# A change to a kernel

A Trainium2 kernel in Tile. Each change is traced through the code before it is run; then its result is given, and at the end why.

## The inputs

From the reference program:

~~~python
D_MODEL = 1024
BATCH = 1
SEQ = 1024
DEPTH = 1
HEAD_DIM = 64
N_SWA_HEADS = 8
N_SWA_KV = 2
WINDOW = 128
BLOCK = 128
N_DSA_HEADS = 4
N_IDX_HEADS = 4
IDX_DIM = 64
TOPK_MAX = 256
N_MEM_HEADS = 4
MEM_LEN = 256
N_BRANCH = 3
D_FF = 4 * D_MODEL
ROPE_THETA = 10000.0
EPS = 1e-6
SWA_WIDTH = N_SWA_HEADS * HEAD_DIM
SWA_KV_WIDTH = N_SWA_KV * HEAD_DIM
DSA_WIDTH = N_DSA_HEADS * HEAD_DIM
MEM_WIDTH = N_MEM_HEADS * HEAD_DIM
IN_SPLITS = (SWA_WIDTH, SWA_KV_WIDTH, SWA_KV_WIDTH,
             DSA_WIDTH, HEAD_DIM, HEAD_DIM,
             N_IDX_HEADS * IDX_DIM, IDX_DIM, N_IDX_HEADS,
             MEM_WIDTH, N_BRANCH * D_MODEL)
D_IN = sum(IN_SPLITS)
kernel_name = "hybrid_swa_dsa_memory_gated_block"
_drawn_inputs = setup_inputs
def setup_inputs(seed: int = 0) -> dict:
    key = jax.random.key(seed)
    ks = jax.random.split(key, 20)
    f32 = jnp.float32
    def nrm(k, shape, scale):
        return jax.random.normal(k, shape, f32) * scale
    def gain(k, shape):
        return 1.0 + 0.02 * jax.random.normal(k, shape, f32)
    return {
        "x": nrm(ks[0], (BATCH, SEQ, D_MODEL), 1.0),
        "mem": nrm(ks[1], (BATCH, MEM_LEN, D_MODEL), 1.0),
        "positions": jnp.broadcast_to(jnp.arange(SEQ, dtype=jnp.int32)[None], (BATCH, SEQ)),
        "g_mix": gain(ks[2], (DEPTH, D_MODEL)),
        "w_in": nrm(ks[3], (DEPTH, D_MODEL, D_IN), D_MODEL ** -0.5),
        "b_gate": nrm(ks[4], (DEPTH, N_BRANCH * D_MODEL), 0.01),
        "sinks": nrm(ks[5], (DEPTH, N_SWA_HEADS), 0.5),
        "g_mem": gain(ks[6], (DEPTH, D_MODEL)),
        "w_mem_kv": nrm(ks[7], (DEPTH, D_MODEL, 2 * MEM_WIDTH), D_MODEL ** -0.5),
        "w_proj_swa": nrm(ks[8], (DEPTH, SWA_WIDTH, D_MODEL), SWA_WIDTH ** -0.5),
        "w_proj_dsa": nrm(ks[9], (DEPTH, DSA_WIDTH, D_MODEL), DSA_WIDTH ** -0.5),
        "w_proj_mem": nrm(ks[10], (DEPTH, MEM_WIDTH, D_MODEL), MEM_WIDTH ** -0.5),
        "w_out": nrm(ks[11], (DEPTH, D_MODEL, D_MODEL), D_MODEL ** -0.5),
        "g_mlp": gain(ks[12], (DEPTH, D_MODEL)),
        "w_mlp_in": nrm(ks[13], (DEPTH, D_MODEL, D_FF), D_MODEL ** -0.5),
        "w_mlp_out": nrm(ks[14], (DEPTH, D_FF, D_MODEL), D_FF ** -0.5),
        "g_final": gain(ks[15], (D_MODEL,)),
    }
def setup_inputs(seed=0):
    import zlib
    import numpy as np
    out = dict(_drawn_inputs(seed))
    spreads = {}
    factors = {'g_mix': 6.439,
     'b_gate': 33.252,
     'sinks': 64.0,
     'g_mem': 8.0,
     'g_mlp': 9.455,
     'g_final': 8.06}
    for name, (base, spread) in spreads.items():
        noise = np.random.default_rng([zlib.crc32(name.encode()), seed]).standard_normal(out[name].shape)
        drawn = base * np.exp(spread * noise) if base else spread * noise
        out[name] = __import__('jax').numpy.asarray(drawn.astype(out[name].dtype))
    for name, factor in factors.items():
        out[name] = (out[name] * factor).astype(out[name].dtype)
    return out
~~~

## The kernel

This version passes the check below. Parts that the changes do not touch are left out, as marked.

~~~python
import math
from contextlib import ExitStack, contextmanager
import numpy as np
import concourse.bass as bass
import concourse.tile as tile
from concourse import mybir
from concourse._compat import with_exitstack
from concourse.masks import make_identity
F32 = mybir.dt.float32
F32R = mybir.dt.float32r
BF16 = mybir.dt.bfloat16
I32 = mybir.dt.int32
# ... lines 13 to 17 left out
P = 128
D = 1024
S = 1024
NT = S // P
KT = D // P
HD = 64
MEM = 256
TOPK = 256
EPS = 1e-6
DFF = 4096
# ... lines 28 to 33 stand in the diff
def _two_pi_parts():
    two_pi = 2.0 * math.pi
    c1 = 6.28125
    c2 = float(np.float32(np.round((two_pi - c1) * 2 ** 21) / 2 ** 21))
    c3 = float(np.float32(two_pi - c1 - c2))
    return c1, c2, c3
@with_exitstack
def kernel_body(
    ctx: ExitStack,
    tc: tile.TileContext,
    x, mem, positions, g_mix, w_in, b_gate, sinks, g_mem, w_mem_kv,
    w_proj_swa, w_proj_dsa, w_proj_mem, w_out, g_mlp, w_mlp_in, w_mlp_out,
    g_final, inv_freq, out,
):
    nc = tc.nc
    x, mem, out = x[0], mem[0], out[0]
# ... lines 50 to 56 stand in the diff
        keep = tc.cur_priority
        tc.cur_priority = bands[name]
        yield
        bands[name] = tc.cur_priority
        tc.cur_priority = keep
    tc.cur_priority = bands["main"]
    dram = ctx.enter_context(tc.tile_pool(name="dram", bufs=1, space=DRAM))
    o_d = [dram.tile([2, P, S], F32, name=f"o_d{i}") for i in range(4)]
    g_d = [dram.tile([P, S], F32, name=f"g_d{i}") for i in range(3 * KT)]
    base = ctx.enter_context(tc.tile_pool(name="base", bufs=1))
    ident = base.tile([P, P], F32, name="ident")
    make_identity(nc, ident)
    def act_copy(o, i):
        nc.scalar.activation(o, i, AF.Copy)
    def big_tiles(pool, nm):
# ... lines 72 to 90 stand in the diff
        y = pool.tile([P, n], F32, tag="nr_y", name=f"y_{nm}")
        t = pool.tile([P, n], F32, tag="nr_t", name=f"t_{nm}")
        nc.vector.tensor_scalar(v, ss, 1.0 / D, EPS, op0=ALU.mult, op1=ALU.add)
        nc.vector.tensor_scalar(hv, v, -0.5, None, op0=ALU.mult)
        yi = y.bitcast(I32)
        nc.vector.tensor_scalar(yi, v.bitcast(I32), 1, None, op0=ALU.arith_shift_right)
        nc.vector.tensor_scalar(yi, yi, -1.0, float(0x5F3759DF), op0=ALU.mult, op1=ALU.add)
        for _ in range(3):
            nc.vector.tensor_tensor(t, y, y, op=ALU.mult)
            nc.vector.tensor_tensor(t, t, hv, op=ALU.mult)
            nc.vector.scalar_tensor_tensor(y, t, 1.5, y, op0=ALU.add, op1=ALU.mult)
        return y
    def mm3(ps, st_hi, st_lo, mv_hi, mv_lo, first, last):
        nc.tensor.matmul(ps, st_lo, mv_hi, start=first, stop=False)
        nc.tensor.matmul(ps, st_hi, mv_lo, start=False, stop=False)
        nc.tensor.matmul(ps, st_hi, mv_hi, start=False, stop=last)
    bigA = ctx.enter_context(tc.tile_pool(name="bigA", bufs=1, side="right", reuse_waits="tile"))
    hT_hi, hT_lo = big_tiles(bigA, "hT")
    ctxA = ExitStack()
    A = ctxA.enter_context(tc.tile_pool(name="A", bufs=1, side="right", reuse_waits="tile"))
    ctxA2 = ExitStack()
    A2 = ctxA2.enter_context(tc.tile_pool(name="A2", bufs=1, reuse_waits="tile"))
# ... lines 113 to 121 stand in the diff
        return psA.tile([P, 512], F32, tag="mm", name=f"mm_{nm}", bufs=1)
    def gt_bank(nm):
        return psA.tile([P, 512], F32, tag="gt", name=f"gt_{nm}", bufs=2)
    def p_tile(shape, nm, dt=F32):
        return A.tile(shape, dt, tag="P", name=f"P_{nm}", bufs=4)
    def norm_transpose(src, g, groups, dst_hi, dst_lo, nm, x_tile):
        t0 = 0
        for group in groups:
            xs, ss = [], A2.tile([P, group], F32, tag="n_ss", name=f"ss_{nm}{t0}", bufs=2)
            for j in range(group):
# ... lines 132 to 138 stand in the diff
            for j in range(group):
                t = t0 + j
                xt = xs[j]
                nc.vector.scalar_tensor_tensor(xt, xt, r[:, j:j + 1], g, op0=ALU.mult, op1=ALU.mult)
                for half in range(2):
                    tp = tr_bank(f"{nm}{t}{half}")
                    for k in range(4):
                        nc.tensor.transpose(tp[:, k * P:(k + 1) * P],
                                            xt[:, (4 * half + k) * P:(4 * half + k + 1) * P], ident)
                    tpv = tp.rearrange("p (k c) -> p k c", k=4)
                    hi = dst_hi[:, 4 * half:4 * half + 4, t * P:(t + 1) * P]
                    lo = dst_lo[:, 4 * half:4 * half + 4, t * P:(t + 1) * P]
                    act_copy(hi, tpv)
# ... lines 152 to 172 left out
    bgate = A2.tile([P, 24], F32, name="bgate")
# ... lines 174 to 192 left out
    for c in _two_pi_parts():
        nc.vector.scalar_tensor_tensor(ang, kk, -c, ang, op0=ALU.mult, op1=ALU.add)
    nc.vector.tensor_scalar(ang, ang, 3.1415925, -3.1415925, op0=ALU.min, op1=ALU.max)
    nc.scalar.activation(ropeS[:, :, 1, :], ang, AF.Sin)
    nc.vector.tensor_scalar(ropeS[:, :, 0, :], ropeS[:, :, 1, :], -1.0, None, op0=ALU.mult)
    nc.scalar.activation(kk, ang, AF.Abs)
    nc.vector.tensor_scalar(kk, kk, -1.0, math.pi / 2, op0=ALU.mult, op1=ALU.add)
    nc.scalar.activation(ropeC, kk, AF.Sin)
    def load_chunk(src, pieces, ncols, nm, prio="w"):
        chunk = []
        for kp in range(KT // 2):
            srcs, c0 = [], 0
            for (c, n) in pieces:
                srcs.append(((slice(None), slice(None), slice(c0, c0 + n)),
# ... lines 207 to 213 stand in the diff
        ps = mm_bank(nm)[:, :ncols]
        for k in range(KT):
            hi, lo = chunk[k // 2]
            sl = slice(t * P, (t + 1) * P)
            mm3(ps, lhs_hi[:, k, sl], lhs_lo[:, k, sl], hi[:, k % 2, :], lo[:, k % 2, :],
                k == 0, k == KT - 1)
        xs = A2.tile([P, ncols], F32, tag="xs", name=f"xs_{nm}", bufs=2)
        act_copy(xs, ps)
# ... lines 222 to 228 stand in the diff
        nc.vector.tensor_tensor(a, v, cb, op=ALU.mult)
        nc.gpsimd.tensor_tensor(b, v[:, :, ::-1, :], sb, op=ALU.mult)
# ... lines 231 to 237 stand in the diff
        for h in range(4):
            nc.tensor.transpose(tp[:, h * P:(h + 1) * P],
                                qs[:, h].rearrange("p a c -> p (a c)").bitcast(F32), ident)
        qT = A.tile([P, 4, P], F32R, tag="qT", name=f"qT_{nm}", bufs=4)
# ... lines 242 to 248 stand in the diff
        tp = tr_bank(f"k_{nm}")[:, :2 * P]
        for j in range(2):
            nc.tensor.transpose(tp[:, j * P:(j + 1) * P],
                                ks[:, j].rearrange("p a c -> p (a c)").bitcast(F32), ident)
        act_copy(kT_dst, tp.rearrange("p (j c) -> p j c", j=2))
    def split_v(v, dst):
        act_copy(dst[..., 0, :], v)
        nc.vector.tensor_tensor(dst[..., 1, :], v, dst[..., 0, :].bitcast(F32), op=ALU.subtract)
    def kT_tile(nm):
        return A.tile([P, 2, S], F32R, tag="kT", name=f"kT_{nm}", bufs=2)
    def v_tile(nm):
        return A.tile([P, NT, 2, HD], F32R, tag="vt", name=f"v_{nm}", bufs=2)
# ... lines 261 to 265 left out
        hi = A.tile([P, 512], F32R, tag="pT_hi", name=f"pTh_{nm}", bufs=2)[:, :n]
        lo = A.tile([P, 512], F32R, tag="pT_lo", name=f"pTl_{nm}", bufs=2)[:, :n]
        act_copy(hi, tp)
        nc.vector.tensor_tensor(lo, tp, hi.bitcast(F32), op=ALU.subtract)
        return hi, lo
    def merge_o(pv, npair, ncol, parity_view, dst, nm):
        lo = A.tile([HD, 512], F32, tag="o_lo", name=f"olo_{nm}", bufs=1)
# ... lines 273 to 277 left out
        for par in range(2):
            nc.vector.tensor_tensor(ob[par * HD:(par + 1) * HD], a[:, :, par, :], b[:, :, par, :],
                                    op=ALU.add)
        nc.sync.dma_start(dst, ob)
    def softmax_exp(pt, m4, n, nm, sink=None):
        nm4 = A.tile([P, 4], F32, tag="sm_n", name=f"nm_{nm}", bufs=2)
        den = A.tile([P, 4], F32, tag="sm_d", name=f"den_{nm}", bufs=2)
        ns = len(pt)
        nc.vector.tensor_scalar(nm4[:, :ns], m4[:, :ns], -0.125, None, op0=ALU.mult)
        for j, (src, dst) in enumerate(pt):
            nc.scalar.activation(dst, src, AF.Exp, bias=nm4[:, j:j + 1], scale=0.125,
                                 accum_out=den[:, j:j + 1])
        if sink is not None:
            es = A.tile([P, 4], F32, tag="sm_s", name=f"es_{nm}", bufs=2)
# ... lines 292 to 304 stand in the diff
                    name, stages = units[i - j]
# ... lines 306 to 311 stand in the diff
    nc.gpsimd.memset(isc[6][:, 7 * P:], -F32_MAX)
    ch_i = load_chunk(w_in, [(C_IDX, 324)], 324, "idx", "main")
    kiT = kT_tile("i")
    def idx_unit(t):
        st = {}
        def prep():
            xs = project(ch_i, hT_hi, hT_lo, t, 324, f"idx{t}")
            r = rope(xs, 5, t, f"i{t}")
            split_k(r[:, 4, :], kiT[:, :, t * P:(t + 1) * P], f"i{t}")
            if t >= 2:
                st["w"] = wi = A2.tile([P, 4], F32, tag="wi", name=f"wi{t}", bufs=2)
                nc.vector.tensor_scalar(wi, xs[:, 320:324], 0.0625, None, op0=ALU.mult)
                st["q"] = split_q(r[:, 0:4, :], f"i{t}")
        def score():
# ... lines 326 to 341 left out
                        rl = A2.tile([P, 512], F32, tag="rl", name=f"rl{t}_{c0}_{h}", bufs=2)[:, :w]
# ... lines 343 to 359 left out
    def mem_kv(part):
        def prep():
# ... lines 362 to 365 left out
            ch = load_chunk(w_mem_kv, [(256 * part, 256)], 256, f"mkv{part}")
            for t in range(2):
                xs = project(ch, mkv[t][0], mkv[t][1], 0, 256, f"mkv{part}{t}")
                if part == 0:
                    for h in range(4):
                        split_k(xs[:, h * HD:(h + 1) * HD],
                                mkv["k"][:, :, h * MEM + t * P:h * MEM + (t + 1) * P], f"m{t}{h}")
                else:
                    split_v(xs.rearrange("p (h c) -> p h c", h=4), mkv["v"][:, t])
        return "attn", [prep]
    units += [mem_norm(0), mem_norm(1), mem_kv(0), mem_kv(1)]
    def topk(grp, on_act):
        gn = f"tk{grp[0]}"
        ng = len(grp)
        def sm(nm_, dt):
# ... lines 381 to 396 stand in the diff
        for b in range(31, -1, -1):
            count()
            nc.vector.tensor_scalar(flip, cnt, fail[0], -1.0 if b == 31 else float(2 ** b),
                                    op0=fail[1], op1=ALU.mult)
            nc.vector.scalar_tensor_tensor(cand, flip, (1 << (b - 1)) if b else 0, cand,
                                           op0=ALU.bitwise_xor, op1=ALU.bitwise_xor)
        return cand_f, cnt
    def select(grp, thr, cnt, on_act):
        gn = f"sl{grp[0]}"
# ... lines 406 to 413 stand in the diff
                up = A2.tile([P, 1], I32, tag="tk_up", name=f"{gn}_up{t}", bufs=2)
                nc.vector.tensor_scalar(le, isc[t], T, 0.0, op0=ALU.is_le, op1=ALU.add, accum_out=c1)
                nc.vector.scalar_tensor_tensor(cum, le, F32_MAX, isc[t], op0=ALU.mult, op1=ALU.add)
                nc.gpsimd.affine_select(out=cum[:, t * P:], in_=cum[:, t * P:], pattern=[[-1, n - t * P]],
                                        base=0, channel_multiplier=1, compare_op=ALU.is_ge, fill=F32_MAX)
                nc.vector.tensor_reduce(mn, cum, axis=AX.X, op=ALU.min)
                nc.vector.tensor_scalar(up, c1, float(n - TOPK), None, op0=ALU.is_le)
                nc.vector.copy_predicated(T, up, mn)
            need = A2.tile([P, 1], F32, tag="tk_need", name=f"{gn}_nd{t}", bufs=2)
            nc.vector.tensor_scalar(le, isc[t], T, 0.0, op0=ALU.is_le, op1=ALU.add, accum_out=c1)
            nc.vector.tensor_scalar(need, c1, float(TOPK - n), POS_BIG, op0=ALU.add, op1=ALU.mult)
            nc.vector.tensor_scalar(eqb, isc[t], T, POS_BIG, op0=ALU.is_equal, op1=ALU.mult)
# ... lines 426 to 435 left out
        st = {}
# ... lines 437 to 487 left out
    def swa_unit(g, t):
        nm = f"s{g}_{t}"
        nb = 2 if t else 1
        n, k0 = nb * P, (t - nb + 1) * P
        st = {}
# ... lines 493 to 518 left out
        def attend():
            pt, pairs, rd = st["p"]
            vt = swa[g][2]
            normalise(pairs, rd)
            pv = None
            for b in range(nb):
                tp = tr_bank(f"pT{nm}{b}")
                for h in range(4):
                    nc.tensor.transpose(tp[:, h * P:(h + 1) * P], pt[:, h, b * P:(b + 1) * P], ident)
                hi, lo = split_pT(tp, f"{nm}{b}")
                if pv is None:
                    pv = pv_bank(nm)
                vv = vt[:, t - nb + 1 + b].rearrange("p a c -> p (a c)")
                nc.tensor.matmul(pv, vv, lo, start=(b == 0), stop=False)
# ... lines 533 to 541 stand in the diff
        st = {}
# ... lines 543 to 555 stand in the diff
            mp = A.tile([P, 2], F32, tag="sm_p", name=f"mp_{nm}", bufs=2)
# ... lines 557 to 563 stand in the diff
                    ps = sc_bank(f"S{nm}{j}{c0}")[:, :w]
                    scores(ps, dsa[t][:, h], dsa["k"], slice(c0, c0 + w))
                    lastp = c0 + w == n
                    nc.vector.tensor_tensor_reduce(
                        pt[:, c0:c0 + w], ps, bias[:, c0:c0 + w], 1.0,
                        -F32_MAX if c0 == 0 else mp[:, j:j + 1], ALU.add, ALU.max,
                        (m4 if lastp else mp)[:, j:j + 1])
            pairs = [(p_, p_) for p_ in pts]
            st["p"] = pts, pairs, softmax_exp(pairs, m4, n, nm)
        def attend():
            pts, pairs, rd = st["p"]
            normalise(pairs, rd)
            pv = None
            for b0 in range(0, nb, 2):
                bs = min(2, nb - b0)
                tp = tr_bank(f"pT{nm}{b0}")[:, :bs * 256]
                for i in range(bs):
                    for j in range(2):
                        nc.tensor.transpose(tp[:, (2 * i + j) * P:(2 * i + j + 1) * P],
                                            pts[j][:, (b0 + i) * P:(b0 + i + 1) * P], ident)
                hi, lo = split_pT(tp, f"{nm}{b0}")
                if pv is None:
                    pv = pv_bank(nm)[:, :256]
                for i in range(bs):
                    b = b0 + i
                    vv = dsa["v"][:, b].rearrange("p a c -> p (a c)")
                    sl = slice(i * 256, (i + 1) * 256)
                    nc.tensor.matmul(pv, vv, lo[:, sl], start=(b == 0), stop=False)
# ... lines 592 to 604 stand in the diff
            for k in range(KT):
                mm3(banks[h], hi[:, k], lo[:, k], hT_hi[:, k, sl], hT_lo[:, k, sl], k == 0, k == KT - 1)
# ... lines 607 to 616 stand in the diff
    C = ctxC.enter_context(tc.tile_pool(name="C", bufs=1, reuse_waits="tile"))
    part = X2.tile([P, KT, S], F32, tag="x2", name="part")
    oT_hi, oT_lo = big_tiles(bigA, "oT")
    def load_o(e):
        raw = C.tile([P, S], F32, tag="oraw", name=f"oraw{e}", bufs=2)
        nc.sync.dma_start(raw, o_d[e // 2][e % 2])
        act_copy(oT_hi[:, e], raw)
        nc.vector.tensor_tensor(oT_lo[:, e], raw, oT_hi[:, e].bitcast(F32), op=ALU.subtract)
# ... lines 625 to 631 stand in the diff
        sl = slice(h * 512, (h + 1) * 512)
        for i in range(ne):
            mm3(ps, hi[:, u0 + i], lo[:, u0 + i], oT_hi[:, e0 + i, sl], oT_lo[:, e0 + i, sl], i == 0, i == ne - 1)
    def proj_src(br, d):
        return w_proj[br][:, d * P:(d + 1) * P].rearrange("(k p) c -> p k c", p=P)
    for e in (0, 1, 2, 3, 6, 7):
        load_o(e)
    for d in range(KT):
        hi, lo = load_unit([((slice(None), slice(0, 4)), proj_src(0, d)), ((slice(None), slice(4, 6)), proj_src(2, d))],
                           f"p{d}", nc.gpsimd, (P, 6, P))
        for h in range(2):
            ps0, ps2 = gt_bank(f"p0_{d}{h}"), gt_bank(f"p2_{d}{h}")
            branch(ps0, hi, lo, 0, 4, 0, h)
# ... lines 645 to 712 stand in the diff
    NC_ = DFF // (FB * P)
    def mlp_up(c):
        hid = []
        for i in range(FB):
            f = c * FB + i
            hi, lo = load_unit(w_mlp_in[:, f * P:(f + 1) * P].rearrange("(k p) c -> p k c", p=P),
                               f"wi{f}", nc.vector)
            hh = M.tile([P, S], F32R, tag="hid_hi", name=f"hh{f}", bufs=2 * FB)
            hl = M.tile([P, S], F32R, tag="hid_lo", name=f"hl{f}", bufs=2 * FB)
            for h in range(2):
                sl = slice(h * 512, (h + 1) * 512)
                ps = mb_bank(f"u{f}{h}")
                for k in range(KT):
                    mm3(ps, hi[:, k], lo[:, k], h2_hi[:, k, sl], h2_lo[:, k, sl], k == 0, k == KT - 1)
                rl = M.tile([P, 512], F32, tag="rl", name=f"rl{f}{h}", bufs=3)
                nc.scalar.activation(rl, ps, AF.Relu)
                nc.vector.tensor_tensor(rl, rl, rl, op=ALU.mult)
                act_copy(hh[:, sl], rl)
                nc.vector.tensor_tensor(hl[:, sl], rl, hh[:, sl].bitcast(F32), op=ALU.subtract)
            hid.append((hh, hl))
        return hid
    def load_down(c):
# ... lines 735 to 741 stand in the diff
        ws = []
        for cc in c:
            ws += load_down(cc)
        nf = len(hid)
        for t in range(NT):
            tsl = slice(t * P, (t + 1) * P)
            for n in range(2):
                cs = slice(n * 512, (n + 1) * 512)
                ps = mb_bank(f"dn{c[0]}{t}{n}")
                for i in range(nf):
                    mm3(ps, hid[i][0][:, tsl], hid[i][1][:, tsl], ws[i][0][:, cs], ws[i][1][:, cs],
                        i == 0, i == nf - 1)
                nc.vector.tensor_tensor(x2[:, t, cs], x2[:, t, cs], ps, op=ALU.add)
            if last:
                ss = X3.tile([P, 1], F32, tag="n_ss", name=f"ss3_{t}", bufs=2)
                jk = X3.tile([P, D], BF16, tag="junk", name=f"jk3_{t}")
                nc.scalar.activation(jk, x2[:, t], AF.Square, accum_out=ss)
                r = rsqrt_newton(X3, ss, 1, f"f_{t}")
                nc.vector.scalar_tensor_tensor(x2[:, t], x2[:, t], r, gf, op0=ALU.mult, op1=ALU.mult)
                nc.sync.dma_start(out[tsl, :], x2[:, t])
    hids = []
    for c in range(NC_):
        hids.append(mlp_up(c))
        if 0 < c < NC_ - 1:
            mlp_down([c - 1], hids[c - 1], False)
    mlp_down([NC_ - 2, NC_ - 1], hids[-2] + hids[-1], True)
_INS = ["x", "mem", "positions", "g_mix", "w_in", "b_gate", "sinks", "g_mem", "w_mem_kv",
        "w_proj_swa", "w_proj_dsa", "w_proj_mem", "w_out", "g_mlp", "w_mlp_in", "w_mlp_out", "g_final"]
_OUTS = [((1, S, D), "float32")]
def kernel(**inputs):
    import concourse.bacc as _bacc
    from concourse.bass_utils import run_bass_kernel_spmd as _run
    nc = _bacc.Bacc("TRN2", target_bir_lowering=False, num_devices=1, dynamic_dma_scratch_size=1024)
    arrays, args = {}, []
    for name in _INS:
        a = np.ascontiguousarray(inputs[name])
        arrays[f"in_{name}_dram"] = a
        args.append(nc.dram_tensor(f"in_{name}_dram", a.shape, mybir.dt.from_np(a.dtype), kind="ExternalInput").ap())
    inv_freq = (10000.0 ** (-np.arange(32) / 32)).astype(np.float32)
    arrays["in_inv_freq_dram"] = inv_freq
    args.append(nc.dram_tensor("in_inv_freq_dram", inv_freq.shape, F32, kind="ExternalInput").ap())
    for i, (shape, dtype) in enumerate(_OUTS):
        args.append(nc.dram_tensor(f"out_{i}_dram", shape, mybir.dt.from_np(np.dtype(dtype)), kind="ExternalOutput").ap())
# ... lines 785 to 788 left out
~~~

## The check

Each version is built for the chip and then run in the instruction-level simulator with its race detector on. The run must end, and the outputs must be finite and agree with the reference within bounds. A version can fail by a data race, a semaphore race, a deadlock, NaN or inf, wrong values, a read of memory that it has not written, or a refusal by the build. The simulator fills memory that was never written with NaN and refuses most reads of bytes that still belong to an earlier tile. Tile gives a tile its slot at its first write; tiles of one tag take their slots in the order in which the code first writes them, while other ready work may be reordered; a deadlock over slots is found when the kernel is built.

## Change 1, to the kernel above

~~~diff
--- before.py
+++ after.py
@@ -28,6 +28,10 @@
 C_IDX, C_MEMQ, C_DSA, C_GATE = 1152, 1476, 768, 1732
 NEG_BIG = -float(2.0 ** 117)
 POS_BIG = float(2.0 ** 117)
+DSA_AHEAD = 4
+LATE_FROM = 2
+GATE_ORDER = [*range(8), *range(16, 24), *range(8, 16)]
+GATES_EARLY = 10
 TK_GROUPS = (((2, 3, 4, 5), False), ((6, 7), True))
 F32_MAX = float(np.finfo(np.float32).max)
 RND = float(1.5 * 2 ** 23)
@@ -50,7 +54,7 @@
     w_in, w_mem_kv, w_out = w_in[0], w_mem_kv[0], w_out[0]
     w_proj = [w_proj_swa[0], w_proj_dsa[0], w_proj_mem[0]]
     w_mlp_in, w_mlp_out = w_mlp_in[0], w_mlp_out[0]
-    bands = {"w": 100, "main": 10 ** 6, "attn": 2 * 10 ** 6, "topk": 3 * 10 ** 6, "dsa": 4 * 10 ** 6,
+    bands = {"crit": 0, "w": 10 ** 5, "main": 10 ** 6, "attn": 2 * 10 ** 6, "topk": 3 * 10 ** 6, "dsa": 4 * 10 ** 6,
              "gate": 5 * 10 ** 6, "tail": 6 * 10 ** 6}
     @contextmanager
     def band(name):
@@ -72,19 +76,26 @@
         hi = pool.tile([P, KT, S], F32R, tag="big_hi", name=f"{nm}_hi")
         lo = pool.tile([P, KT, S], F32R, tag="big_lo", name=f"{nm}_lo")
         return hi, lo
-    def split_load(pool, tags, bufs, shape, srcs, nm, lo_engine):
-        raw = pool.tile(list(shape), F32, tag=f"{tags}_raw", name=f"raw_{nm}", bufs=bufs[0])
+    def split_load(slots, shape, srcs, nm, lo_engine):
+        raw, hi, lo = (pool.tile(list(shape), dt, tag=tag, name=f"{part}_{nm}", bufs=bufs)
+                       for (pool, tag, bufs), dt, part in zip(slots, (F32, F32R, F32R), ("raw", "hi", "lo")))
         for (sl, src) in srcs:
             nc.sync.dma_start(raw if sl is None else raw[sl], src)
-        hi = pool.tile(list(shape), F32R, tag=f"{tags}_hi", name=f"hi_{nm}", bufs=bufs[1])
-        lo = pool.tile(list(shape), F32R, tag=f"{tags}_lo", name=f"lo_{nm}", bufs=bufs[1])
         act_copy(hi, raw)
         lo_engine.tensor_tensor(lo, raw, hi.bitcast(F32), op=ALU.subtract)
         return hi, lo
+    late = {"pool": None, "n": 0}
     def load_unit(src, nm, lo_engine, shape=(P, KT, P), prio="w"):
         srcs = src if isinstance(src, list) else [(None, src)]
+        slots = [(base, "st_raw", 1), (base, "st_hi", 2), (base, "st_lo", 2)]
+        if late["pool"]:
+            if late["n"] % 2 == 1 and late["n"] > LATE_FROM:
+                slots[0] = (late["pool"], "w3_raw", 1)
+            if late["n"] % 3 == 2 and late["n"] > LATE_FROM:
+                slots[1:] = [(late["pool"], "w3_hi", 1), (late["pool"], "w3_lo", 1)]
+            late["n"] += 1
         with band(prio):
-            return split_load(base, "st", (1, 2), shape, srcs, nm, lo_engine)
+            return split_load(slots, shape, srcs, nm, lo_engine)
     def rsqrt_newton(pool, ss, n, nm):
         hv = pool.tile([P, n], F32, tag="nr_hv", name=f"hv_{nm}")
         v = pool.tile([P, n], F32, tag="nr_v", name=f"v_{nm}")
@@ -113,9 +124,9 @@
     ctxP = ExitStack()
     psA = ctxP.enter_context(tc.tile_pool(name="psA", bufs=1, space=PSUM))
     def tr_bank(nm):
-        return psA.tile([P, 512], F32, tag="tr", name=f"tr_{nm}", bufs=2)
+        return psA.tile([P, 512], F32, tag="trsc", name=f"tr_{nm}", bufs=4)
     def sc_bank(nm):
-        return psA.tile([P, 512], F32, tag="sc", name=f"sc_{nm}", bufs=2)
+        return psA.tile([P, 512], F32, tag="trsc", name=f"sc_{nm}", bufs=4)
     def pv_bank(nm):
         return psA.tile([P, 512], F32, tag="pv", name=f"pv_{nm}", bufs=1)
     def mm_bank(nm):
@@ -132,7 +143,7 @@
                 t = t0 + j
                 xt = x_tile([P, D], f"x_{nm}{t}")
                 nc.sync.dma_start(xt, src[t * P:(t + 1) * P, :])
-                junk = A2.tile([P, D], BF16, tag="junk_a", name=f"j_{nm}{t}", bufs=1)
+                junk = A2.tile([P, D], BF16, tag="rl", name=f"j_{nm}{t}", bufs=2)
                 nc.scalar.activation(junk, xt, AF.Square, accum_out=ss[:, j:j + 1])
                 xs.append(xt)
             r = rsqrt_newton(A2, ss, group, f"{nm}{t0}")
@@ -207,7 +218,7 @@
                              src[kp * 2 * P:(kp + 1) * 2 * P, c:c + n].rearrange("(k p) c -> p k c", p=P)))
                 c0 += n
             with band(prio):
-                hi, lo = split_load(A2, "ch", (2, 4), (P, 2, ncols), srcs, f"{nm}{kp}", nc.gpsimd)
+                hi, lo = split_load([(A2, "ch_raw", 2), (A2, "ch_hi", 4), (A2, "ch_lo", 4)], (P, 2, ncols), srcs, f"{nm}{kp}", nc.gpsimd)
             chunk.append((hi, lo))
         return chunk
     def project(chunk, lhs_hi, lhs_lo, t, ncols, nm):
@@ -222,7 +233,7 @@
         return xs
     def rope(xs, nh, t, nm):
         v = xs[:, :nh * HD].rearrange("p (h two c) -> p h two c", two=2, c=32)
-        a = A2.tile([P, nh, 2, 32], F32, tag="ropea", name=f"ra_{nm}", bufs=2)
+        a = A2.tile([P, nh, 2, 32], F32, tag="ropea", name=f"ra_{nm}", bufs=3)
         b = A2.tile([P, nh, 2, 32], F32, tag="ropeb", name=f"rb_{nm}", bufs=1)
         cb = ropeC[:, t, None, None, :].to_broadcast([P, nh, 2, 32])
         sb = ropeS[:, t, None, :, :].to_broadcast([P, nh, 2, 32])
@@ -231,7 +242,7 @@
         nc.vector.tensor_tensor(a, a, b, op=ALU.add)
         return a.rearrange("p h two c -> p h (two c)")
     def split_q(q, nm):
-        qs = A2.tile([P, 4, 2, HD], F32R, tag="qs", name=f"qs_{nm}", bufs=1)
+        qs = A2.tile([P, 4, 2, HD], F32R, tag="qs", name=f"qs_{nm}", bufs=2)
         act_copy(qs[:, :, 0, :], q)
         nc.vector.tensor_tensor(qs[:, :, 1, :], q, qs[:, :, 0, :].bitcast(F32), op=ALU.subtract)
         tp = tr_bank(f"q_{nm}")
@@ -242,7 +253,7 @@
         act_copy(qT, tp.rearrange("p (h c) -> p h c", h=4))
         return qT
     def split_k(k, kT_dst, nm):
-        ks = A2.tile([P, 2, 2, HD], F32R, tag="ks", name=f"ks_{nm}", bufs=1)
+        ks = A2.tile([P, 2, 2, HD], F32R, tag="ks", name=f"ks_{nm}", bufs=2)
         kb = k[:, None, :].to_broadcast([P, 2, HD])
         act_copy(ks[:, 0], kb)
         nc.vector.tensor_tensor(ks[:, 1], kb, ks[:, 0].bitcast(F32), op=ALU.subtract)
@@ -292,13 +303,13 @@
             nc.vector.scalar_tensor_tensor(es, sink, 0.125, nm4, op0=ALU.mult, op1=ALU.add)
             nc.scalar.activation(es, es, AF.Exp)
             nc.vector.tensor_tensor(den, den, es, op=ALU.add)
-        rd = A.tile([P, 4], F32, tag="sm_r", name=f"rd_{nm}", bufs=3)
+        rd = A.tile([P, 4], F32, tag="sm_r", name=f"rd_{nm}", bufs=4)
         nc.vector.reciprocal(rd[:, :ns], den[:, :ns])
         return rd
     def normalise(pt, rd):
         for j, (_, dst) in enumerate(pt):
             nc.gpsimd.tensor_scalar(dst, dst, rd[:, j:j + 1], 1.0, op0=ALU.mult, op1=ALU.mult)
-    def pipeline(units, depth=3):
+    def pipeline(units, depth=4):
         for i in range(len(units) + depth - 1):
             for j in range(depth):
                 if 0 <= i - j < len(units):
@@ -306,6 +317,8 @@
                     if j < len(stages):
                         with band(name):
                             stages[j]()
+    def idle():
+        pass
     units = []
     isc_n = {t: (t + 1) * P if t < 6 else S for t in range(2, NT)}
     isc = {t: A.tile([P, isc_n[t]], F32, name=f"isc{t}") for t in range(2, NT)}
@@ -381,16 +394,15 @@
             return A2.tile([P, ng], dt, tag=f"tk_{nm_}{grp[0]}", name=f"{gn}_{nm_}")
         cand, flip, cnt = sm("c", I32), sm("x", I32), sm("n", F32)
         cand_f = cand.bitcast(F32)
+        jk = A2.tile([P, S], BF16, tag="rl", name=f"{gn}_jk", bufs=2)
         def count():
             for j, t in enumerate(grp):
                 n = isc_n[t]
                 if on_act:
-                    jk = A2.tile([P, S], BF16, tag="junk_a", name=f"{gn}_jk", bufs=1)[:, :n]
-                    nc.scalar.activation(jk, isc[t], AF.Sign, bias=cand_f[:, j:j + 1], scale=-1.0,
+                    nc.scalar.activation(jk[:, :n], isc[t], AF.Sign, bias=cand_f[:, j:j + 1], scale=-1.0,
                                          accum_out=cnt[:, j:j + 1])
                 else:
-                    jk = A2.tile([P, S], BF16, tag="junk", name=f"{gn}_jk", bufs=1)[:, :n]
-                    nc.vector.tensor_scalar(jk, isc[t], cand_f[:, j:j + 1], 0.0, op0=ALU.is_ge,
+                    nc.vector.tensor_scalar(jk[:, :n], isc[t], cand_f[:, j:j + 1], 0.0, op0=ALU.is_ge,
                                             op1=ALU.add, accum_out=cnt[:, j:j + 1])
         fail = (float(S - 2 * TOPK), ALU.is_gt) if on_act else (float(TOPK), ALU.is_lt)
         nc.vector.memset(cand, 0)
@@ -406,8 +418,8 @@
         for j, t in enumerate(grp):
             n = isc_n[t]
             T, c1 = thr[:, j:j + 1], cnt[:, j:j + 1]
-            le = A2.tile([P, S], BF16, tag="junk", name=f"{gn}_le{t}", bufs=1)[:, :n]
-            eqb = A2.tile([P, S], BF16, tag="junk_a", name=f"{gn}_eq{t}", bufs=1)[:, :n]
+            le = A2.tile([P, S], BF16, tag="rl", name=f"{gn}_le{t}", bufs=2)[:, :n]
+            eqb = A2.tile([P, S], BF16, tag="rl", name=f"{gn}_eq{t}", bufs=2)[:, :n]
             cum = A2.tile([P, S], F32, tag="cum", name=f"{gn}_cum{t}")[:, :n]
             if on_act:
                 mn = A2.tile([P, 1], F32, tag="tk_mn", name=f"{gn}_mn{t}", bufs=2)
@@ -533,9 +545,18 @@
                 nc.tensor.matmul(pv, vv, hi, start=False, stop=(b == nb - 1))
             merge_o(pv, 2, P, "p (a two q) -> p a two q",
                     o_d[g][:, :, t * P:(t + 1) * P].rearrange("a p q -> p a q"), nm)
-        return "attn", [prep, score, attend]
+        return "attn", [prep, score, idle, attend]
     units += [swa_unit(g, t) for g in range(2) for t in range(NT)]
     dsa = {}
+    def dsa_prep(t):
+        nm = f"dp{t}"
+        if t == 0:
+            dsa["w"], dsa["k"], dsa["v"] = load_chunk(w_in, [(C_DSA, 384)], 384, "dsa"), kT_tile("d"), v_tile("d")
+        xs = project(dsa["w"], hT_hi, hT_lo, t, 384, nm)
+        r = rope(xs, 5, t, nm)
+        split_k(r[:, 4, :], dsa["k"][:, :, t * P:(t + 1) * P], nm)
+        split_v(xs[:, 320:384], dsa["v"][:, t])
+        dsa[t] = split_q(r[:, 0:4, :], nm)
     def dsa_unit(t, hp):
         nm = f"d{t}_{hp}"
         n, nb = (t + 1) * P, t + 1
@@ -543,13 +564,9 @@
         def prep():
             if hp:
                 return
-            if t == 0:
-                dsa["w"], dsa["k"], dsa["v"] = load_chunk(w_in, [(C_DSA, 384)], 384, "dsa"), kT_tile("d"), v_tile("d")
-            xs = project(dsa["w"], hT_hi, hT_lo, t, 384, nm)
-            r = rope(xs, 5, t, nm)
-            split_k(r[:, 4, :], dsa["k"][:, :, t * P:(t + 1) * P], nm)
-            split_v(xs[:, 320:384], dsa["v"][:, t])
-            dsa[t] = split_q(r[:, 0:4, :], nm)
+            for u in range(min(DSA_AHEAD, NT)) if t == 0 else [t + DSA_AHEAD - 1]:
+                if u < NT:
+                    dsa_prep(u)
         def score():
             bias = isc[t] if t >= 2 else c_mask[:, 2 * P - n:]
             m4 = A.tile([P, 4], F32, tag="sm_m", name=f"m_{nm}", bufs=2)
@@ -557,7 +574,12 @@
             pts = []
             for j in range(2):
                 h = 2 * hp + j
-                pt = p_tile([P, n], f"{nm}{j}")
+                if (2 * t + hp) % 3 == 2:
+                    if "p" not in dsa:
+                        dsa["p"] = A.tile([P, 2, S], F32, tag="kT", name="P_dsa", bufs=2)
+                    pt = dsa["p"][:, j, :n]
+                else:
+                    pt = p_tile([P, n], f"{nm}{j}")
                 pts.append(pt)
                 for c0 in range(0, n, 512):
                     w = min(512, n - c0)
@@ -592,13 +614,13 @@
                     nc.tensor.matmul(pv, vv, hi[:, sl], start=False, stop=(b == nb - 1))
             merge_o(pv, 1, P, "p (a two q) -> p a two q",
                     o_d[2][hp:hp + 1, :, t * P:(t + 1) * P].rearrange("a p q -> p a q"), nm)
-        return "dsa", [prep, score, attend]
+        return "dsa", [prep, score, idle, attend]
     units += [dsa_unit(t, hp) for t in range(NT) for hp in range(2)]
     pipeline(units)
     tc.cur_priority = bands["gate"]
-    for j in range(24):
+    for i, j in enumerate(GATE_ORDER):
         c0 = C_GATE + j * P
-        hi, lo = load_unit(w_in[:, c0:c0 + P].rearrange("(k p) c -> p k c", p=P), f"g{j}", nc.gpsimd, prio="gate" if j < 2 else "w")
+        hi, lo = load_unit(w_in[:, c0:c0 + P].rearrange("(k p) c -> p k c", p=P), f"g{j}", nc.gpsimd, prio="gate" if i < 2 else "w")
         banks = [gt_bank(f"g{j}_{h}") for h in range(2)]
         for h in range(2):
             sl = slice(h * 512, (h + 1) * 512)
@@ -607,10 +629,12 @@
         for h in range(2):
             with band("w"):
                 gs = A2.tile([P, 512], F32, tag="gs", name=f"gs{j}_{h}", bufs=2)
-                nc.vector.tensor_scalar(gs, banks[h], bgate[:, j:j + 1], None, op0=ALU.add)
+                if i < GATES_EARLY:
+                    nc.scalar.activation(gs, banks[h], AF.Sigmoid, bias=bgate[:, j:j + 1])
+                else:
+                    nc.vector.tensor_scalar(gs, banks[h], bgate[:, j:j + 1], None, op0=ALU.add)
                 nc.sync.dma_start(g_d[j][:, h * 512:(h + 1) * 512], gs)
     ctxA2.close()
-    ctxA.close()
     tc.cur_priority = bands["tail"]
     X2 = ctx.enter_context(tc.tile_pool(name="X2", bufs=1, reuse_waits="tile"))
     ctxC = ExitStack()
@@ -625,7 +649,8 @@
     def gated(br, d, h, ps):
         gt = C.tile([P, 512], F32, tag="gl", name=f"gl{d}{h}{br}", bufs=6)
         nc.sync.dma_start(gt, g_d[br * KT + d][:, h * 512:(h + 1) * 512])
-        nc.scalar.activation(gt, gt, AF.Sigmoid)
+        if GATE_ORDER.index(br * KT + d) >= GATES_EARLY:
+            nc.scalar.activation(gt, gt, AF.Sigmoid)
         nc.vector.tensor_tensor(gt, gt, ps, op=ALU.mult)
         return gt
     def branch(ps, hi, lo, e0, ne, u0, h):
@@ -645,68 +670,81 @@
             branch(ps2, hi, lo, 6, 2, 4, h)
             t0, t2 = gated(0, d, h, ps0), gated(2, d, h, ps2)
             nc.gpsimd.tensor_tensor(part[:, d, h * 512:(h + 1) * 512], t0, t2, op=ALU.add)
+    ctxA.close()
     ctxP.close()
+    ctxG = ExitStack()
+    G = ctxG.enter_context(tc.tile_pool(name="G", bufs=1, side="right", reuse_waits="tile"))
     psB = ctx.enter_context(tc.tile_pool(name="psB", bufs=1, space=PSUM, reuse_waits="tile"))
-    X3 = ctx.enter_context(tc.tile_pool(name="X3", bufs=1, side="right", reuse_waits="tile"))
     def mb_bank(nm):
         return psB.tile([P, 512], F32, tag="mm", name=f"mb_{nm}", bufs=6)
     def tb_bank(nm):
         return psB.tile([P, 512], F32, tag="tp", name=f"tb_{nm}", bufs=2)
-    mg_hi, mg_lo = big_tiles(C, "mg")
+    mg_hi, mg_lo = big_tiles(G, "mg")
     for e in (4, 5):
         load_o(e)
-    for d in range(KT):
-        hi, lo = load_unit(proj_src(1, d), f"p1_{d}", nc.gpsimd, (P, 2, P))
-        for h in range(2):
-            sl = slice(h * 512, (h + 1) * 512)
-            ps1 = mb_bank(f"p1_{d}{h}")
+    for h in range(2):
+        sl = slice(h * 512, (h + 1) * 512)
+        for d in range(KT):
+            if d % 4 == 0:
+                p1 = load_unit(w_proj[1][:, d * P:(d + 4) * P].rearrange("(k p) c -> p k c", p=P),
+                               f"p1_{h}{d}", nc.vector, (P, 2, 512))
+            hi, lo = (w[:, :, d % 4 * P:(d % 4 + 1) * P] for w in p1)
+            ps1 = (mb_bank, tb_bank)[h](f"p1_{d}{h}")
             branch(ps1, hi, lo, 4, 2, 0, h)
             t1 = gated(1, d, h, ps1)
             nc.gpsimd.tensor_tensor(t1, t1, part[:, d, sl], op=ALU.add)
             act_copy(mg_hi[:, d, sl], t1)
             nc.vector.tensor_tensor(mg_lo[:, d, sl], t1, mg_hi[:, d, sl].bitcast(F32), op=ALU.subtract)
+    ctxC.close()
+    X3 = ctx.enter_context(tc.tile_pool(name="X3", bufs=1, reuse_waits="tile"))
+    late["pool"] = X3
     x2 = X2.tile([P, NT, D], F32, tag="x2", name="x2")
     h2_hi, h2_lo = big_tiles(bigA, "h2T")
     g2 = X3.tile([P, D], F32, tag="gvec", name="g_mlp_t")
     nc.sync.dma_start(g2, g_mlp[0].partition_broadcast(P))
     for tg in range(2):
+        ss = X3.tile([P, 2, 4], F32, tag="n_ss4", name=f"ss2_{tg}", bufs=2)
         for n in range(2):
             cs = slice(n * 512, (n + 1) * 512)
             banks = [mb_bank(f"o{tg}{n}{i}") for i in range(4)]
             for kp in range(KT // 2):
                 hi, lo = load_unit(w_out[kp * 2 * P:(kp + 1) * 2 * P, cs].rearrange("(k p) c -> p k c", p=P),
-                                   f"wo{tg}{n}{kp}", nc.vector, (P, 2, 512))
+                                   f"wo{tg}{n}{kp}", (nc.vector, nc.gpsimd)[tg], (P, 2, 512))
                 for i in range(4):
                     ts_ = slice((4 * tg + i) * P, (4 * tg + i + 1) * P)
                     for kk_ in range(2):
                         k = 2 * kp + kk_
                         mm3(banks[i], mg_hi[:, k, ts_], mg_lo[:, k, ts_], hi[:, kk_], lo[:, kk_],
                             k == 0, k == KT - 1)
+            with band("crit"):
+                for i in range(4):
+                    t = 4 * tg + i
+                    xr = X3.tile([P, 512], F32, tag="xn", name=f"xr{t}{n}", bufs=2)
+                    nc.sync.dma_start(xr, x[t * P:(t + 1) * P, cs])
+                    nc.vector.tensor_tensor(x2[:, t, cs], banks[i], xr, op=ALU.add)
+                    jk = X3.tile([P, 512], BF16, tag="junk", name=f"jk2_{t}{n}")
+                    nc.scalar.activation(jk, x2[:, t, cs], AF.Square, accum_out=ss[:, n, i:i + 1])
+        with band("crit"):
+            nc.vector.tensor_tensor(ss[:, 0], ss[:, 0], ss[:, 1], op=ALU.add)
+            r = rsqrt_newton(X3, ss[:, 0], 4, f"h2_{tg}")
             for i in range(4):
                 t = 4 * tg + i
-                xr = X3.tile([P, 512], F32, tag="xr", name=f"xr{t}{n}", bufs=2)
-                nc.sync.dma_start(xr, x[t * P:(t + 1) * P, cs])
-                nc.vector.tensor_tensor(x2[:, t, cs], banks[i], xr, op=ALU.add)
-        for i in range(4):
-            t = 4 * tg + i
-            ss = X3.tile([P, 1], F32, tag="n_ss", name=f"ss2_{t}", bufs=2)
-            jk = X3.tile([P, D], BF16, tag="junk", name=f"jk2_{t}")
-            nc.scalar.activation(jk, x2[:, t], AF.Square, accum_out=ss)
-            r = rsqrt_newton(X3, ss, 1, f"h2_{t}")
-            xn = X3.tile([P, D], F32, tag="xn", name=f"xn{t}", bufs=1)
-            nc.vector.scalar_tensor_tensor(xn, x2[:, t], r, g2, op0=ALU.mult, op1=ALU.mult)
-            for half in range(2):
-                tp = tb_bank(f"h2{t}{half}")
-                for k in range(4):
-                    nc.tensor.transpose(tp[:, k * P:(k + 1) * P],
-                                        xn[:, (4 * half + k) * P:(4 * half + k + 1) * P], ident)
-                tpv = tp.rearrange("p (k c) -> p k c", k=4)
-                hi = h2_hi[:, 4 * half:4 * half + 4, t * P:(t + 1) * P]
-                lo = h2_lo[:, 4 * half:4 * half + 4, t * P:(t + 1) * P]
-                act_copy(hi, tpv)
-                nc.vector.tensor_tensor(lo, tpv, hi.bitcast(F32), op=ALU.subtract)
-    ctxC.close()
-    M = ctx.enter_context(tc.tile_pool(name="M", bufs=1, reuse_waits="tile"))
+                xn = X3.tile([P, D], F32, tag="xn", name=f"xn{t}", bufs=2)
+                for half in range(2):
+                    hs = slice(half * 512, (half + 1) * 512)
+                    (nc.vector, nc.gpsimd)[half].scalar_tensor_tensor(xn[:, hs], x2[:, t, hs], r[:, i:i + 1], g2[:, hs],
+                                                                      op0=ALU.mult, op1=ALU.mult)
+                    tp = tb_bank(f"h2{t}{half}")
+                    for k in range(4):
+                        nc.tensor.transpose(tp[:, k * P:(k + 1) * P],
+                                            xn[:, (4 * half + k) * P:(4 * half + k + 1) * P], ident)
+                    tpv = tp.rearrange("p (k c) -> p k c", k=4)
+                    hi = h2_hi[:, 4 * half:4 * half + 4, t * P:(t + 1) * P]
+                    lo = h2_lo[:, 4 * half:4 * half + 4, t * P:(t + 1) * P]
+                    act_copy(hi, tpv)
+                    nc.vector.tensor_tensor(lo, tpv, hi.bitcast(F32), op=ALU.subtract)
+    ctxG.close()
+    M = ctx.enter_context(tc.tile_pool(name="M", bufs=1, side="right", reuse_waits="tile"))
     gf = X3.tile([P, D], F32, tag="gvec", name="g_final_t")
     nc.sync.dma_start(gf, g_final.partition_broadcast(P))
     FB = 2
@@ -735,7 +773,7 @@
         ws = []
         for i in range(FB):
             f = c * FB + i
-            ws.append(split_load(M, "w2", (2, 2 * FB), (P, D),
+            ws.append(split_load([(M, "w2_raw", 2), (M, "w2_hi", 2 * FB), (M, "w2_lo", 2 * FB)], (P, D),
                                  [(None, w_mlp_out[f * P:(f + 1) * P, :])], f"w2_{f}", nc.vector))
         return ws
     def mlp_down(c, hid, last):
~~~

### Trace

1. The hunks in order.
   - Constants `DSA_AHEAD`, `LATE_FROM`, `GATE_ORDER`, `GATES_EARLY`; bands gain `crit` and `w` moves.
   - `split_load` takes slots; `load_unit` may use `w3_*` slots of a late pool.
   - PSUM tags `tr` and `sc` merge into `trsc`, 4 banks.
   - Norm junk moves to tag `rl`; chunk slots are respelled.
   - `ropea` goes 2 to 3, `qs` and `ks` 1 to 2, `sm_r` 3 to 4.
   - Pipeline depth goes 3 to 4, with an `idle` stage. Topk and select scratch move to `rl`.
   - DSA preparation runs ahead; every third DSA unit takes `P_dsa` in tag `kT`.
   - Gates are reordered, ten with an early sigmoid.
   - Pool A closes later; G and M are on the right, X3 on the left. The p1 loop is h-major. The w_out stage sums squares per half and splits `xn` between two engines.

2. PSUM: `trsc` 4 + `pv` 1 + `mm` 1 + `gt` 2 = 8 banks. Later `psB` has 6 + 2 = 8. Both fit.

3. Does depth 4 overrun `dsa["p"]`? At step i, the traced order is prep(i), score(i-1), idle(i-2), attend(i-3). Unit 2 scores at step 3 and attends at step 5, relative to the first DSA unit. Unit 5, the next with remainder 2, scores at step 6. The last such unit is 14, scoring at 15, after unit 11 attended at 14. Writes follow the old reads in program order, so Tile orders them.

4. Tag `P` has 4 slots. In steady state three units are live and one uses `P_dsa`, so 2 + 2 = 4. At the boundary, step U+2 scores DSA unit 1 while the last SWA unit (1 tile, `pt[:, h, ...]`) and DSA unit 0 (2 tiles) are live: 5 tiles. The fifth waits for SWA's `attend`, traced just after. Can that be a cycle through the merged `trsc`?

5. Run it. Step U+2 first runs `dsa_prep(4)`. Its `qT` is the fifth beside 0 to 3, so its copy waits for DSA unit 1's score while holding one bank. Unit 1's score takes one bank for j=0, which drains, and one for j=1, held until the fifth P slot frees. SWA's `attend` then takes a bank, copies it out through `split_pT`, and frees it for b=1. Blocked until that slot frees: one bank, since the `qT` copy waits only for j=1's matmuls, which need no `P` slot; three are usable. The `attend` needs no `qT` or new `P` slot, so it finishes, then j=1. The allocation described is from a free pool, so b=1 can take any free bank. It closes, narrowly.

6. Step U itself prepares t=0..3 while the last SWA `qT` is live: the fifth waits for SWA's score with one bank held and three free. That score's P tile has room. Step U+4 prepares t=5 and waits for `score` of (1,1), whose two P tiles fit beside unit 1's two. For t of at least 2, a score waits on the selected `isc`, and only later DSA work is queued behind it.

7. Tag `kT`: `P_dsa` is first written at step U+3. The last SWA key read is the score at step U. `[P, 2, S]` F32 is 8192 bytes, the same as `kT`. In the SWA and DSA units `sm_r` has 3 live of 4.

8. Tag `rl`: 512 F32 and 1024 BF16 are both 2048 bytes. A topk `jk` lives through 32 rounds. `le` and `eqb` are live together in two slots; if the second is held by another group's `jk`, that group's counting does not depend on `select`. `jk` is only a discarded output. Unit placement is left out, but apart from `le`, which stays live together with `eqb`, none of the printed holders waits on a later `rl` tile.

9. Space in the first phase: A2 grows 1280 + 2048 + 1024 and loses 4096, so +256 bytes; `sm_r` adds one small slot. With A still open, X2 + C is 32 + 8 + 12 = 52 KiB, under the at least 56 KiB of printed A2 tags.

10. Space in the MLP phase, bytes. Base 512 + 20480 = 20992. X2 32768. X3: gvec 4096, xn 8192, junk 2048, w3 12288, small tiles 256 = 26880. bigA 65536. M: hid 32768, rl 6144, w2_raw 8192, w2_hi and w2_lo 32768 = 79872. Sum 226048. The Trainium skill's SBUF page gives 224 KiB active, 229376; its usual 16 KiB scratch is set to 1024 here (`dynamic_dma_scratch_size=1024`), leaving about 228,200. The old mg phase already totalled 214.5 KiB, so that reading holds. Spare: about 2,100, if left-out lines add nothing to base.

11. Pool stacks: on the left X2, C, then X3 after C closes; on the right bigA, A, then G, then M. Each closes on top of its side. Late slots: `(P, KT, P)` and `(P, 2, 512)` are both 4096 bytes. Single `w3` slots are consumed by the unit that fills them.

12. Gates: positions 0 to 9 are j 0..7, 16, 17. Those receive sigmoid with bias `bgate[:, j:j+1]`; `gated` skips its own sigmoid exactly for index under 10. The others add bias, then sigmoid. `g_d[j]` indexing is unchanged, so every gate gets one sigmoid.

13. p1: for h and d=0,4 the load covers columns d*P to (d+4)*P; d=5 slices 128:256. Contraction blocks 0,1 pair with oT 4,5. `part` is fully read before `x2` takes its slot.

14. w_out: `ss[:, n, i:i+1]` is written for both n and four i before `ss[:, 0] += ss[:, 1]`. `r` is [P,4], indexed by i. `xr` and `xn` share two slots; `xr` releases after its add, `xn` after its transposes into `tb` banks, with no back edge. With n=1, four banks need two of n=0's six-bank remainder, freed by the `crit` adds.

15. Is the new `gpsimd.scalar_tensor_tensor` legal? Its operands `xn`, `x2`, `r`, `g2` are all SBUF F32, so the PSUM ban does not apply. The Trainium skill does not say whether this form is refused on GpSimd. The second `lo_engine` also sees only SBUF.

16. Forecast: no certain fault. The riskiest access is the boundary wait on `trsc`, `qT` and `P`, closed because SWA's `attend` needs only a freed bank and its `split_pT` releases it. Left over are the space margin of about 2,100 bytes and the GpSimd operation. A pass is expected.

Verdict before the run: it passes the check (chance of passing: 77 in 100).

### Result

The version was refused by the build.

~~~text
ValueError: I-8452: Engine Pool is invalid for TensorScalarPtr instruction. Must be DVE. A scalar_tensor_tensor runs only on the Vector engine (DVE), and the compiler refuses the program. Use nc.vector.scalar_tensor_tensor
  line 824, in kernel: kernel_body(tc, *args)
  line 735, in kernel_body: (nc.vector, nc.gpsimd)[half].scalar_tensor_tensor(xn[:, hs], x2[:, t, hs], r[:, i:i + 1], g2[:, hs],
~~~

## Trying a fix

The build refuses the instruction that step 15 left undecided. I-8452 says that TensorScalarPtr, which is what `scalar_tensor_tensor` becomes, is invalid on Pool and must be on DVE. At line 735 of the message, `(nc.vector, nc.gpsimd)[half]` picks GpSimd at `half` = 1; the first pass, `half` = 0, is on the Vector engine. The SBUF placement of the operands does not help, because the engine itself is refused. The change set this off when it split the `xn` product between engines. A repair can form x2 times r times g2 for the second half with operations that GpSimd takes. Moving both halves to `nc.vector` would also build, but would undo the split. `normalise` already uses `nc.gpsimd.tensor_scalar` with a per-partition scalar, and `nc.gpsimd.tensor_tensor` stands in the p1 loop. No other printed line calls `scalar_tensor_tensor` on GpSimd.

~~~diff
--- before.py
+++ after.py
@@ -733,6 +733,10 @@
                 for half in range(2):
                     hs = slice(half * 512, (half + 1) * 512)
-                    (nc.vector, nc.gpsimd)[half].scalar_tensor_tensor(xn[:, hs], x2[:, t, hs], r[:, i:i + 1], g2[:, hs],
-                                                                      op0=ALU.mult, op1=ALU.mult)
+                    if half:
+                        nc.gpsimd.tensor_scalar(xn[:, hs], x2[:, t, hs], r[:, i:i + 1], 1.0, op0=ALU.mult, op1=ALU.mult)
+                        nc.gpsimd.tensor_tensor(xn[:, hs], xn[:, hs], g2[:, hs], op=ALU.mult)
+                    else:
+                        nc.vector.scalar_tensor_tensor(xn[:, hs], x2[:, t, hs], r[:, i:i + 1], g2[:, hs],
+                                                       op0=ALU.mult, op1=ALU.mult)
                     tp = tb_bank(f"h2{t}{half}")
                     for k in range(4):
~~~

Both GpSimd forms already occur in the passing kernel, in-place use included, and the product keeps its order, x2 by r and then by g2. No tile or slot is added. The second operation reads the partitions that the same Q7 core wrote. The build stopped while tracing, so scheduling is still untested: the margin of about 2,100 bytes and the boundary wait on `trsc`, `qT` and `P` could hide a second fault. A pass is more likely than not. Chance of passing: 77 in 100.

The patched version passed the check.

The run confirms that the patch cures the fault: the build accepts both GpSimd operations and the check passes, though the patched version was not run on a chip. The split between two engines stays; the second half costs one more GpSimd instruction and gives up no other part of the change. The printed code shows no other place to mend. The run supports steps 5 and 10 only in their outcome: no deadlock, and the tiles fit.

## Why change 1 failed

Here the build decides by operation and engine: `scalar_tensor_tensor` belongs to the Vector engine, wherever its operands lie. The rule comes from the compiler's message. Before the change the whole row was scaled by one `nc.vector.scalar_tensor_tensor(xn, x2[:, t], r, g2, ...)`, so the rule was met without being tested.

On a chip. The build refuses this version, so no program exists and nothing reaches a chip.

The trace in hindsight. Step 15 stops short. It asks the right question, settles only the operands' memory and dtype, and leaves the operation itself open; step 16 then says "no certain fault", which is false, and forecasts a pass over that open point. The printed code gave a warning: every other printed `scalar_tensor_tensor` is on `nc.vector`, while `nc.gpsimd` carries `tensor_tensor`, `tensor_scalar`, `memset` and `affine_select`. That pattern suggests the rule without proving it.

Step 14 is also loose. "Four banks need two of n=0's six-bank remainder" misstates the count: six `mm` banks less four leave two free, and two more must be freed by n=0's adds.

The refusal tested neither step 5 nor step 10. The patched version changes none of the tile counts or sizes and passes, so the boundary wait on `trsc`, `qT` and `P` does close and the tiles do fit. The sum of 226048 bytes recounts from its own terms, but the run does not prove the spare of about 2,100, since left-out lines may use some of it.

To carry over. When a change moves an instruction to another engine, also by indexing a tuple such as `(nc.vector, nc.gpsimd)[half]`, check that this exact operation is allowed there, apart from where its operands live. `scalar_tensor_tensor` is accepted only on the Vector engine.
